# A change to a kernel

A Trainium2 kernel in raw Bass. Each change is traced through the code before it is run; then its result is given, and at the end why.

## The inputs

From the reference program:

~~~python
D_MODEL = 1024
BATCH = 1
SEQ = 512
DEPTH = 1
HEAD_DIM = 64
MIX_WIDTH = D_MODEL
A_WIDTH = D_MODEL // 4
A_HEADS = A_WIDTH // HEAD_DIM
A_DK = HEAD_DIM
A_DV = HEAD_DIM
B_WIDTH = D_MODEL // 2
B_BLOCKS = B_WIDTH // HEAD_DIM
B_CONV = 4
LRU_C = 8.0
C_WIDTH = MIX_WIDTH - A_WIDTH - B_WIDTH
C_HEADS = C_WIDTH // HEAD_DIM
C_DV = HEAD_DIM
C_DK = C_DV // 2
C_GATE_RANK = 16
C_GATE_NORM = 16.0
CHUNK = 64
D_FF = 2688
FFN_CONV = 3
EPS = 1e-6
F_FLOOR = 1e-20
IN_SIZES = (A_HEADS * A_DK, A_HEADS * A_DK, A_HEADS * A_DV, A_HEADS * A_DV,
            B_WIDTH, B_WIDTH,
            C_HEADS * C_DK, C_HEADS * C_DK, C_WIDTH, C_WIDTH, C_GATE_RANK)
IN_SPLITS = tuple(int(s) for s in np.cumsum(IN_SIZES)[:-1])
IN_COLS = int(sum(IN_SIZES))
DEPTH_2 = 2
Q_BLOCK = 128
N_MIXERS = 2
DIFF_HEADS = 8
DIFF_HEAD_DIM = D_MODEL // (2 * DIFF_HEADS)
SB_HEADS = 16
SB_HEAD_DIM = D_MODEL // SB_HEADS
N_GROUPS = 4
EXPERTS_PER_GROUP = 8
N_EXPERTS = N_GROUPS * EXPERTS_PER_GROUP
def setup_inputs(seed=0):
    out = dict(first_inputs(seed))
    for name, value in second_inputs(seed + 1).items():
        if name != "x":
            out[name + "_2"] = value
    return out
def setup_inputs(seed=0):
    import zlib
    import numpy as np
    out = dict(_drawn_inputs(seed))
    spreads = {}
    factors = {'rg_b_a': 4.77,
     'rg_b_x': 3.14,
     'gla_b_gate': 3.288,
     'gla_norm': 2.746,
     'norm1_g_2': 4.777,
     'norm2_g_2': 3.682,
     'diff_lambda_q2_2': 4.326,
     'diff_lambda_k2_2': 8.0,
     'diff_subln_g_2': 6.368,
     'router_group_b_2': 6.657,
     'router_expert_b_2': 7.187,
     'final_norm_g_2': 2.954}
    for name, (base, spread) in spreads.items():
        noise = np.random.default_rng([zlib.crc32(name.encode()), seed]).standard_normal(out[name].shape)
        drawn = base * np.exp(spread * noise) if base else spread * noise
        out[name] = jnp.asarray(drawn.astype(out[name].dtype))
    for name, factor in factors.items():
        out[name] = (out[name] * factor).astype(out[name].dtype)
    return out
~~~

## The kernel

This version passes the check below. Parts that the changes do not touch are left out, as marked.

~~~python
from contextlib import ExitStack, contextmanager
import concourse.bass as bass
from concourse import mybir
ALU = mybir.AluOpType
ACT = mybir.ActivationFunctionType
AX_X = mybir.AxisListType.X
F32 = mybir.dt.float32
I32 = mybir.dt.int32
U8 = mybir.dt.uint8
P = 128
T = 512
TT = T // P
D = 1024
KD = D // P
# ... lines 15 to 21 left out
RANK = 16
# ... lines 23 to 28 left out
DIFF_HEADS, SB_HEADS = 8, 16
# ... lines 30 to 39 left out
RING = 6
SLOT_F = KD * 512
# ... lines 42 to 56 left out
def rows_strided(w):
    return w.rearrange("(p k) n -> p k n", p=P)
def rows_tiled(w):
    return w.rearrange("(k p) n -> p k n", p=P)
class Piece:
    def __init__(self, loads, group, used, used_at):
        self.loads, self.group, self.used, self.used_at = loads, group, used, used_at
class Stream:
    def __init__(self, kit, landed):
        self.kit, self.landed, self.pieces, self.count, self.at = kit, landed, [], [0] * RING, []
    def add(self, loads, group, used, used_at):
        slot = len(self.pieces) % RING
        self.count[slot] += 16 * len(loads)
        self.at.append(self.count[slot])
        self.pieces.append(Piece(loads, group, used, used_at))
        return len(self.pieces) - 1
    def view(self, n, chunks=KD, cols=512):
        flat = self.kit.ring[:, n % RING, 0:chunks * cols]
        return flat.rearrange("p (k n) -> p k n", k=chunks)
    def wait(self, eng, n):
        eng.wait_ge(self.landed[n % RING], self.at[n])
    def load(self, sp, n):
        if n >= RING:
            before = self.pieces[n - RING]
            sp.wait_ge(self.kit.used[before.group][before.used], before.used_at)
        for dst, src in self.pieces[n].loads:
# ... lines 83 to 89 left out
NORM_COUNTS = {"sq_act": 2, "sq_dve": 2, "var": 1, "root": 1, "rstd_set": 1, "xn_act": 2, "xn_dve": 2, "turned": KD,
               "hT_act": KD // 2, "hT_dve": KD // 2}
ROW_NORM_COUNTS = {"sq_act": TT, "var": 1, "root": 1, "rstd_set": 1, "normed": TT}
def norm_scalar(act, k, s, x_ready):
# ... lines 94 to 102 left out
    for c in range(1, KD, 2):
        s.after(act, "turned", c + 1)
        act.activation(k.hT[:, c, :], k.ps[:, c, :], ACT.Identity, bias=s.shift(c), scale=s.gain(c)).then_inc(s.sems["hT_act"], 1)
def norm_vector(dve, k, s, x_ready, gains_ready):
# ... lines 107 to 119 left out
    for c in range(0, KD, 2):
        s.after(dve, "turned", c + 1)
        dve.tensor_scalar(k.hT[:, c, :], k.ps[:, c, :], s.gain(c), s.shift(c), ALU.mult, ALU.add).then_inc(s.sems["hT_dve"], 1)
def norm_tensor(pe, k, s):
    for tt in range(TT):
        s.after(pe, "xn_act" if tt % 2 else "xn_dve", tt // 2 + 1)
        for c in range(KD):
            mm = pe.transpose(k.ps[:, c, tt * P:(tt + 1) * P], k.xn[:, tt, c::KD], k.ident[:, :])
            if tt == TT - 1:
                mm.then_inc(s.sems["turned"], 1)
def hT_ready(eng, s):
    s.after(eng, "hT_act", KD // 2)
    s.after(eng, "hT_dve", KD // 2)
# ... lines 133 to 148 left out
def features(pe, out, w, cols, x, chunks=KD):
    for c in range(chunks):
        mm = pe.matmul(out, w[:, c, cols], x[:, c, :], start=(c == 0), stop=(c == chunks - 1))
    return mm
def tokens(pe, out, x, tt, w, chunks=KD):
    for c in range(chunks):
        mm = pe.matmul(out, x[:, c, tt * P:(tt + 1) * P], w[:, c, :], start=(c == 0), stop=(c == chunks - 1))
    return mm
# ... lines 157 to 162 stand in the diff
    base = 10 * t
    if kind == "turn":
# ... lines 165 to 169 left out
A_UNITS = unit_of(2, "turn")
def tile_units(t):
    pairs = (0,) if t < 2 else (0, 1)
    out = [("turn", 0, 0), ("state", 0, 0)]
    out += [("level", i, pair) for i in range(N_LEVELS) for pair in pairs]
    return out + [("out", 0, pair) for pair in pairs]
class Tile:
    def __init__(self, k, t):
# ... lines 178 to 182 left out
        self.cum = k.lfA[:, t, :] if t < 2 else k.lfC
        self.v = k.VA if t < 2 else k.VC
        self.v0 = t * P if t < 2 else 0
        self.width = self.heads * HEAD
# ... lines 187 to 229 stand in the diff
        if kind == "out":
            return out_pair(tile, pair)
        u = unit_of(t, kind, i, pair)
        if u >= 2:
            pe.wait_ge(s.unit_emptied, u - 1)
        a, b = unit_banks(k, u)
        if kind == "turn":
            pe.wait_ge(s.prep_ready, PREPS * t + 1)
            for c in range(TT - 1):
# ... lines 239 to 245 stand in the diff
        else:
            if i < len(LEVELS):
                pe.wait_ge(s.prep_ready, PREPS * t + 3 + i)
                left = right = k.qk[:, i % 2, :]
            else:
                left, right = tile.key, tile.q
            for n, out in enumerate((a, b)):
                rows = tile.rows(2 * pair + n)
                for c in range(TT):
                    tok = slice(c * P, (c + 1) * P)
                    mm = pe.matmul(out[:, tok], left[rows, tok], right[rows, tok], start=True, stop=True)
        mm.then_inc(s.unit_done, 1)
    def out_pair(tile, pair):
# ... lines 259 to 265 stand in the diff
        for c in range(TT):
            head = 2 * t if t < 2 else 2 * pair
            col = c % 2 * 256 + head * HEAD
            out = k.ps[:, 2 + c // 2, col:col + P]
            if c:
                pe.matmul(out, k.q0[:, t % 2, c * P:(c + 1) * P], k.st(t, c - 1)[:, pair * P:(pair + 1) * P],
                          start=True, stop=False, skip_group_check=True)
            for n in range(2):
                v = tile.v[:, c, (head + n) * HEAD:(head + n + 1) * HEAD]
                mm = pe.matmul(out[:, n * HEAD:(n + 1) * HEAD], k.scores(t, 2 * pair + n)[:, c * P:(c + 1) * P], v,
                               start=(c == 0), stop=True, skip_group_check=True)
        mm.then_inc(s.out_done, 1)
    def turn_outputs(ready, emptied, at):
        pe.wait_ge(ready, 1)
        for f in range(2):
# ... lines 281 to 299 stand in the diff
    pe.wait_ge(s.bd_landed, 16 * 4)
    for t in range(B_TILES):
        for g in range(2):
            j = B_GATE_JOB + 2 * t + g
            free(j)
# ... lines 305 to 329 stand in the diff
    pe.wait_ge(s.A_emptied, 2)
    pe.wait_ge(s.C_emptied, 2)
    pe.wait_ge(s.oT_pool, B_TILES)
    pe.wait_ge(s.unit_emptied, UNITS)
    pe.wait_ge(s.main_emptied, JOBS_1)
    for half in range(2):
        n = k.w_out_piece + half
        k.stream1.wait(pe, n)
        for tt in range(TT):
            bank = 4 * half + tt
            tokens(pe, k.ps[:, bank, :], k.oT, tt, k.w(n)).then_inc(s.w_out_done, 1)
def first_block_scalar(act, k):
# ... lines 342 to 348 stand in the diff
        elif j < 4:
            act.activation(k.lfA[:, j - 2, :], bank, ACT.Sigmoid)
            ins = act.activation(k.keyA[:, j - 2, :], bank, ACT.Sigmoid, scale=-1.0)
        elif j < 8:
            act.copy(k.VA[:, j - 4, 0:256], bank[:, 0:256])
            ins = act.activation(k.VA[:, j - 4, 256:512], bank[:, 256:512], ACT.Silu)
        elif j < 12:
            ins = act.copy(k.xb[:, j - 8, B_TAPS - 1:], bank)
        elif j < 16:
            if j == 12:
                act.wait_ge(s.masks_ready, 1)
            ins = act.copy(k.gg[:, j - 12, :], bank)
        elif j == 16:
            ins = act.mul(k.qC, bank, C_DK ** -0.5)
        elif j == 17:
            ins = act.copy(k.kC, bank)
        elif j == 18:
            ins = act.copy(k.lr[:, :], bank[0:RANK, :])
        elif j < GATE_JOB:
            act.copy(k.VC[:, j - 19, 0:256], bank[:, 0:256])
            ins = act.activation(k.VC[:, j - 19, 256:512], bank[:, 256:512], ACT.Silu)
        elif j == GATE_JOB:
            ins = act.activation(k.lfC, bank, ACT.Identity, bias=k.col("gla_b", 0), scale=1.0)
        elif j < ADA_JOB:
            t, g = divmod(j - B_GATE_JOB, 2)
            if g == 0:
                if t == 0:
                    act.wait_ge(s.A_normed, 1)
                ins = act.activation(k.ga[:, t, :], bank, ACT.Sigmoid, bias=k.col("rg_b_a", t), scale=1.0)
            else:
                ins = act.activation(k.xb[:, t, B_TAPS - 1:], bank, ACT.Sigmoid, bias=k.col("rg_b_x", t), scale=1.0)
        else:
            a, kind = divmod(j - ADA_JOB, 2)
            if kind == 0:
                ins = act.copy(k.part[:, :], bank)
            else:
# ... lines 385 to 391 stand in the diff
    def prep(t, kind, i):
        tile = k.tiles[t]
        if kind == "q0":
            act.wait_ge(s.cum_ready, t + 1)
            if t == 2:
                act.wait_ge(s.out_done, 1)
            act.activation(k.q0[:, t % 2, :], tile.cum, ACT.Exp).then_inc(s.exp_ready, 1)
            return
        n = (PREPS - 1) * t + (0 if kind == "kd" else 1 + i)
        act.wait_ge(s.arg_ready, n + 1)
        arg = k.arg[:, n % 2, :]
        act.activation(arg, arg, ACT.Exp).then_inc(s.exp_ready, 1)
# ... lines 404 to 418 left out
    for j in range(9):
        empty(j)
    act.wait_ge(s.f_ready, 1)
    act.activation(k.lfA[:, :, :], k.lfA[:, :, :], ACT.Ln)
    act.activation(k.f2[:, :, :], k.f2[:, :, :], ACT.Ln).then_inc(s.ln_ready, 1)
# ... lines 424 to 438 stand in the diff
    act.wait_ge(s.par_act, 6)
    act.activation(k.f2c, k.f2c, ACT.Ln, bias=k.one_col, scale=1.0).then_inc(s.ln_ready, 1)
    for j in range(B_GATE_JOB, ADA_JOB):
        empty(j)
# ... lines 443 to 453 stand in the diff
                act.wait_ge(s.B_sqrt_used, t - 1)
            act.activation(k.th[:, t % 2, :], k.ga[:, t, :], ACT.Tanh, scale=k.sp8[:, t:t + 1]).then_inc(s.B_tanh, 1)
            act.wait_ge(s.B_tanh, t + 1)
            act.activation(k.ga[:, t, :], k.ga[:, t, :], ACT.Exp, scale=k.sp8n[:, t:t + 1]).then_inc(s.B_a, 1)
        if 0 <= t < B_TILES and step == 1:
# ... lines 459 to 464 left out
def first_block_vector(dve, k, ch):
# ... lines 466 to 477 left out
    dve.reciprocal(k.sp_x[:, :], k.sp_x[:, :]).then_inc(s.sp_recip, 1)
# ... lines 479 to 485 stand in the diff
        ch.after(a)
# ... lines 487 to 496 left out
    def cumulate(t):
        cum = k.tiles[t].cum
        for c in range(TT):
            part = cum[:, c * P:(c + 1) * P]
            ins = dve.tensor_tensor_scan(part, k.ones[:, :], part, 0.0, ALU.mult, ALU.add)
        ins.then_inc(s.cum_ready, 1)
        dve.wait_ge(s.cum_ready, t + 1)
    def prep(t, kind, i):
        tile = k.tiles[t]
        n = (PREPS - 1) * t + (0 if kind == "kd" else 1 + i)
        p = PREPS * t + {"kd": 0, "q0": 1}.get(kind, 2 + i)
        dve.wait_ge(s.exp_ready, p + 1)
        if kind == "kd":
            if t:
                dve.wait_ge(s.unit_done, unit_of(t - 1, "turn") + 1)
            ins = dve.tensor_tensor(k.kd[:, :], tile.key, k.arg[:, n % 2, :], ALU.mult)
        elif kind == "q0":
            q0 = k.q0[:, t % 2, :]
            ins = dve.tensor_tensor(q0, q0, tile.q, ALU.mult)
        else:
            if i >= 2:
                dve.wait_ge(s.unit_done, unit_of(t, "level", i - 2, 1 if t == 2 else 0) + 1)
            elif t:
                dve.wait_ge(s.unit_done, unit_of(t, "turn"))
            seg = {"l": LEVELS[i], "h": 2}
            out = k.qk[:, i % 2, :].rearrange("p (s h l) -> p s h l", **seg)
            e = k.arg[:, n % 2, :].rearrange("p (s h l) -> p s h l", **seg)
            kk = tile.key.rearrange("p (s h l) -> p s h l", **seg)
            qq = tile.q.rearrange("p (s h l) -> p s h l", **seg)
            dve.tensor_tensor(out[:, :, 0, :], kk[:, :, 0, :], e[:, :, 0, :], ALU.mult)
            ins = dve.tensor_tensor(out[:, :, 1, :], qq[:, :, 1, :], e[:, :, 1, :], ALU.mult)
        ins.then_inc(s.prep_ready, 1)
    def empty(t, kind, i=0, pair=0):
        tile = k.tiles[t]
        u = unit_of(t, kind, i, pair)
        assert u == n_units[0]
        n_units[0] += 1
        dve.wait_ge(s.unit_done, u + 1)
        a, b = unit_banks(k, u)
        if kind == "turn":
            if t:
                dve.wait_ge(s.out_done, t)
            ins = dve.tensor_copy(k.kdT[:, :, :].rearrange("p c d -> p (c d)"), a[:, 0:3 * P])
        elif kind == "state":
            for c in range(TT - 1):
                m = ch.mark(dve.memset(k.st(t, c), 0.0))
            ch.after(m)
            for c in range(TT - 1):
                for h in range(tile.heads):
                    own = slice(h * HEAD, (h + 1) * HEAD)
                    r = tile.rows(h)
                    src = (a[r, c * P + h * HEAD:c * P + (h + 1) * HEAD] if t < 2 else
                           (a, b)[c // 2][r, c % 2 * 256 + h * HEAD:c % 2 * 256 + (h + 1) * HEAD])
                    if c == 0:
                        m = dve.tensor_copy(k.st(t, 0)[r, own], src)
                    else:
                        m = dve.scalar_tensor_tensor(out=k.st(t, c)[r, own], in0=k.st(t, c - 1)[r, own], scalar=k.eL[r, c:c + 1],
                                                     in1=src, op0=ALU.mult, op1=ALU.add)
                    if c < TT - 2:
                        m = ch.mark(m)
                if c < TT - 2:
                    ch.after(m)
            ins = m
        else:
            mask = k.masks[:, i, :].unsqueeze(1).to_broadcast([P, TT, P])
            if i == 0 and pair == 0 and t:
                dve.wait_ge(s.out_done, t)
            if i == 0 and t == 0:
                dve.wait_ge(s.masks_ready, 1)
                dve.wait_ge(s.S_clear, 1)
            if i:
                dve.wait_ge(s.unit_emptied, u if t < 2 else u - 1)
            for n, bank in enumerate((a, b)):
                sc = k.scores(t, 2 * pair + n)
                ins = dve.copy_predicated(sc.rearrange("p (c i) -> p c i", c=TT), mask, bank.rearrange("p (c i) -> p c i", c=TT))
        ins.then_inc(s.unit_emptied, 1)
    def attend(t):
        cumulate(t)
        prep(t, "kd", 0)
        dve.wait_ge(s.exp_ready, PREPS * t + 2)
        ends = k.q0[:, t % 2, :].rearrange("p (c i) -> p c i", c=TT)[:, :, P - 1]
        ch.link(dve.tensor_copy(k.eL[:, :], ends))
        prep(t, "q0", 0)
        prep(t, "level", 0)
        prep(t, "level", 1)
        empty(t, "turn")
        empty(t, "state")
        for i in range(N_LEVELS):
            for pair in range(1 if t < 2 else 2):
                empty(t, "level", i, pair)
            if i + 2 < len(LEVELS):
                prep(t, "level", i + 2)
            if t == 2 and i in (2, 4, 5, 7):
# ... lines 590 to 596 stand in the diff
        ch.link(dve.tensor_tensor(gi, a, a, ALU.mult))
        ch.link(dve.scalar_tensor_tensor(out=th, in0=gi, scalar=1.0, in1=th, op0=ALU.add, op1=ALU.mult))
# ... lines 599 to 613 left out
        dve.tensor_tensor(k.onorm[:, :, :], k.onorm[:, :, :], v[:, :, 256:512], ALU.mult).then_inc(normed, 1)
    attend(0)
# ... lines 616 to 622 stand in the diff
        for tap in range(B_TAPS - 1):
            ins = dve.scalar_tensor_tensor(out=out, in0=k.xb[:, t, tap:tap + T], scalar=k.col("rg_w", tap * B_TILES + t),
# ... lines 625 to 629 left out
    ch.link(dve.tensor_scalar(k.lfC, k.lfC, 0.0, 1.0 / GATE_NORM, ALU.min, ALU.mult))
    ch.link(dve.scalar_tensor_tensor(out=k.lfC, in0=k.f2c, scalar=-1.0 / GATE_NORM, in1=k.lfC, op0=ALU.mult, op1=ALU.add))
# ... lines 632 to 635 left out
    head_norm(1, k.VC, s.C_normed)
# ... lines 637 to 643 left out
def first_block_gpsimd(pool, k):
# ... lines 645 to 647 left out
    def prep(t, kind, i):
        tile = k.tiles[t]
        n = (PREPS - 1) * t + (0 if kind == "kd" else 1 + i)
        if n >= 2:
            t2, m = divmod(n - 2, PREPS - 1)
            pool.wait_ge(s.prep_ready, PREPS * t2 + (1 if m == 0 else 2 + m))
        arg = k.arg[:, n % 2, :]
        if kind == "kd":
            pool.wait_ge(s.cum_ready, t + 1)
            c = tile.cum.rearrange("p (c i) -> p c i", c=TT)
            ins = pool.tensor_tensor(arg.rearrange("p (c i) -> p c i", c=TT), c[:, :, P - 1:P].to_broadcast([P, TT, P]), c, ALU.subtract)
        else:
            half = LEVELS[i]
            c = tile.cum.rearrange("p (s h l) -> p s h l", h=2, l=half)
            out = arg.rearrange("p (s h l) -> p s h l", h=2, l=half)
            mid = c[:, :, 0, half - 1:half].to_broadcast([P, T // (2 * half), half])
            pool.tensor_tensor(out[:, :, 0, :], mid, c[:, :, 0, :], ALU.subtract)
# ... lines 665 to 671 stand in the diff
        e, x, y, z = k.sp_e, k.sp_x, k.sp_y, k.sp_z
        pool.wait_ge(s.sp_recip, 1)
# ... lines 674 to 682 left out
        ch.link(pool.tensor_tensor(y[:, :], y[:, :], z[:, :], ALU.add))
        ch.link(pool.tensor_scalar(k.sp8[:, :], y[:, :], LRU_C, None, ALU.mult))
# ... lines 685 to 691 stand in the diff
    pool.wait_ge(s.unit_done, A_UNITS)
    pool.wait_ge(s.prep_ready, 2 * PREPS)
    pool.memset(k.bd[:, :, :, :], 0.0).then_inc(s.bd_clear, 1)
    pool.wait_ge(s.bd_clear, 1)
    for g, w in enumerate((k.rg_w_a, k.rg_w_x)):
# ... lines 697 to 703 stand in the diff
        pool.wait_ge(s.B_scan, t + 1)
# ... lines 705 to 709 left out
DOWN_CHUNKS = [(0, 8), (8, 8), (16, 5)]
def ffn_tensor(pe, k):
    s = k.s
    hT_ready(pe, k.norms[1])
    for c in range(FFN_PIECES):
        cols = len(gate_tiles(c)) * P
        for val in range(2):
            n = k.ffn_piece + 2 * c + val
            k.stream1.wait(pe, n)
            for g in gate_tiles(c):
                if g >= 4:
                    pe.wait_ge(s.ffn_val_out if val else s.ffn_gate_out, g - 3)
                mm = features(pe, k.ps[:, 4 * val + g % 4, :], k.stream1.view(n, cols=cols),
                              slice(g % 4 * P, (g % 4 + 1) * P), k.hT)
# ... lines 724 to 726 left out
    for half in range(2):
        for r, (c0, nc_) in enumerate(DOWN_CHUNKS):
            n = k.down_piece + 3 * half + r
            k.stream1.wait(pe, n)
            w = k.stream1.view(n, chunks=nc_)
            for tt in range(TT):
# ... lines 733 to 737 left out
                elif tt == TT - 1:
# ... lines 739 to 780 left out
def qkv_tensor(pe, k, a):
    for j in range(QKV_JOBS):
        n = a.first_piece + j // 4
        if j % 4 == 0:
            a.stream.wait(pe, n)
# ... lines 786 to 789 left out
        bank = k.ps[:, j % 4, :]
        if j < 16:
            mm = features(pe, bank, a.stream.view(n), slice(j % 4 * P, (j % 4 + 1) * P), k.hT)
        else:
            mm = tokens(pe, bank, k.hT, j % 4, a.stream.view(n))
# ... lines 795 to 809 left out
def out_proj_tensor(pe, k, a):
    for half in range(2):
        n = a.first_piece + 6 + half
        a.stream.wait(pe, n)
        for tt in range(TT):
            tokens(pe, k.ps[:, 4 * half + tt, :], k.oT, tt, a.stream.view(n)).then_inc(a.out, 1)
def out_proj_vector(dve, k, a, gate, tmp):
    dve.wait_ge(a.gate_ready, 1)
    for half in range(2):
        for tt in range(TT):
            j = 4 * half + tt
            dve.wait_ge(a.out, j + 1)
            cols = slice(half * 512, (half + 1) * 512)
            dve.tensor_tensor(tmp[:, j % 2, :], k.ps[:, j, :], gate[:, cols], ALU.mult).then_inc(a.gated, 1)
            dve.wait_ge(a.gated, j + 1)
            dve.tensor_tensor(k.x[:, tt, cols], k.x[:, tt, cols], tmp[:, j % 2, :], ALU.add).then_inc(a.x_ready, 1)
DIFF_UNITS = DIFF_HEADS * TT
def diff_tensor(pe, k, a):
    def scores(i):
        h, qt = divmod(i, TT)
        if i >= 2:
            pe.wait_ge(a.biased, 2 * i - 2)
        for m in range(2):
            r = slice(m * HEAD, (m + 1) * HEAD)
# ... lines 834 to 836 left out
    def turn(i):
        pe.wait_ge(a.weighed, i + 1)
        if i >= 2:
            pe.wait_ge(a.turned_out, i - 1)
        for kt in range(i % TT + 1):
            cols = slice(kt * P, (kt + 1) * P)
            mm = pe.transpose(k.ps[:, 4 + i % 2, cols], k.sm[:, i % 2, 0, cols], k.ident[:, :])
        mm.then_inc(a.turned, 1)
    def values(i):
        h, qt = divmod(i, TT)
        pe.wait_ge(a.turned_out, i + 1)
        if h >= 2 and qt == 0:
            pe.wait_ge(a.oT_out, h - 1)
        for kt in range(qt + 1):
            mm = pe.matmul(k.ps[:, 6 + h % 2, qt * P:(qt + 1) * P], k.aT[:, i % 2, kt * P:(kt + 1) * P],
                           k.v[:, kt, h * P:(h + 1) * P], start=(kt == 0), stop=(kt == qt))
        mm.then_inc(a.valued, 1)
    def turn_head(h):
        pe.wait_ge(a.head_normed, h + 1)
        for tt in range(TT):
            mm = pe.transpose(k.ps[:, 6 + h % 2, tt * P:(tt + 1) * P], k.hd[:, tt * P:(tt + 1) * P], k.ident[:, :])
# ... lines 858 to 872 stand in the diff
        if i < DIFF_UNITS:
            kw = (i % TT + 1) * P
# ... lines 875 to 879 left out
        if 1 <= i <= DIFF_UNITS:
# ... lines 881 to 898 left out
def diff_vector(dve, k, a, ch):
    slopes = head_slopes()
    def front(i):
        h, qt = divmod(i, TT)
# ... lines 903 to 934 left out
    for i in range(DIFF_UNITS + 3):
        if i < DIFF_UNITS:
            front(i)
        if 1 <= i <= DIFF_UNITS:
# ... lines 939 to 943 left out
def sb_cols(kt, frm=None):
    frm = kt if frm is None else frm
    return slice(SB_AT[kt] + (frm - kt) * P, SB_AT[kt] + (TT - kt) * P)
def sb_tensor(pe, k, a):
    z, between = k.ps[:, 0:3, :].rearrange("p b n -> p (b n)"), k.ps[:, 3:6, :].rearrange("p b n -> p (b n)")
    def scores(h):
        if h:
            pe.wait_ge(a.log_sig, h)
        r = slice(h % 2 * HEAD, (h % 2 + 1) * HEAD)
# ... lines 953 to 956 left out
    def sums(h):
# ... lines 958 to 960 left out
        for kt in range(TT):
            for st in range(kt, TT):
                lhs = k.later[:, :] if st == kt else k.ones[:, :]
                mm = pe.matmul(between[:, sb_cols(kt, st)], lhs, k.sp[:, sb_cols(st)],
                               start=(st == kt), stop=(st == TT - 1))
        mm.then_inc(a.summed, 1)
    def values(h):
        pe.wait_ge(a.a_masked, h + 1)
        if h % 2 == 0 and h >= 4:
            pe.wait_ge(a.oT_out, h // 2 - 1)
        out = k.ps[h % 2 * HEAD:(h % 2 + 1) * HEAD, 6 + h // 2 % 2, :]
        for kt in range(TT):
            mm = pe.matmul(out[:, kt * P:T], k.v[:, kt, h * HEAD:(h + 1) * HEAD], k.tt[:, h % 2, sb_cols(kt)],
                           start=(kt == 0), stop=(kt == TT - 1))
        mm.then_inc(a.valued, 1)
    pe.wait_ge(a.proj_act, QKV_JOBS // 2)
    pe.wait_ge(a.proj_dve, QKV_JOBS // 2)
    for h in range(SB_HEADS + 2):
# ... lines 979 to 982 left out
        if h >= 2:
            values(h - 2)
# ... lines 985 to 1035 left out
def router_tensor(pe, k, m):
    hT_ready(pe, m.norm)
    pe.wait_ge(m.router_landed, 64)
    for tt in range(TT):
        for c in range(KD):
            mm = pe.matmul(k.ps[:, 0, tt * 36:(tt + 1) * 36], k.hT[:, c, tt * P:(tt + 1) * P], k.rw[:, c, :],
                           start=(c == 0), stop=(c == KD - 1))
# ... lines 1043 to 1049 left out
        mm = pe.matmul(k.ps[:, 2, 0:E], k.ones[:, :], k.sel[:, src, :], start=(src == 0), stop=(src == TT - 1))
    mm.then_inc(m.ranked, 1)
def router_vector(dve, k, m, ch):
    f = k.route
    def first_of(out, values, top, order, n, scratch):
        ch.link(dve.tensor_tensor(scratch, values, top.to_broadcast([P, TT, n]), ALU.is_equal))
        ch.link(dve.tensor_tensor(scratch, scratch, order.unsqueeze(1).to_broadcast([P, TT, n]), ALU.mult))
# ... lines 1057 to 1122 left out
def moe_sync(sp, k, m):
    n = pair_count(sp, k, m)
    sp.wait_ge(m.scattered, 16 * 2 * TT)
    with sp.Fori(0, n) as i:
# ... lines 1127 to 1130 left out
        for kind, (w, landed, used) in enumerate(((m.w_gate, m.gate_landed, m.gated), (m.w_up, m.up_landed, m.upped),
                                                  (m.w_down, m.down_landed, m.downed))):
            sp.wait_ge(used, i + 1)
# ... lines 1134 to 1137 left out
def moe_tensor(pe, k, m):
# ... lines 1139 to 1142 left out
    with pe.Fori(0, n) as i:
# ... lines 1144 to 1166 left out
        for half in range(2):
            for c in range(KH):
                for b, slots in enumerate(halves):
# ... lines 1170 to 1173 left out
def moe_scalar(act, k, m):
# ... lines 1175 to 1177 left out
    with act.Fori(0, n) as i:
        act.wait_ge(m.x_turned, i + 2)
        act.wait_ge(m.upped, i + 1)
        for c in range(KD // 2):
# ... lines 1182 to 1195 left out
def moe_vector(dve, k, m):
# ... lines 1197 to 1199 left out
    with dve.Fori(0, n) as i:
        dve.wait_ge(m.x_turned, i + 2)
        dve.wait_ge(m.upped, i + 1)
        for c in range(KD // 2, KD):
# ... lines 1204 to 1240 left out
PARAM_AT = {name: sum(n for _, n in PARAM_ROWS[:i]) for i, (name, _) in enumerate(PARAM_ROWS)}
# ... lines 1242 to 1244 left out
def make_constants(pool, k, ch):
# ... lines 1246 to 1255 left out
    for i, half in enumerate(LEVELS):
# ... lines 1257 to 1265 left out
    it = k.iota_i
    for c0, cn, step, base in ((0, GROUPS, -1, GROUPS), (4, E, -1, E), (36, 8, BLOCK, 0), (44, PAIRS, 2, 0), (68, MAX_BLOCKS, 1, 0)):
        ins = pool.iota(it[:, c0:c0 + cn], pattern=[[step, cn]], base=base, channel_multiplier=0)
    ch.link(ins)
    pool.tensor_copy(k.iota[:, :], it[:, :]).then_inc(s.iota_ready, 1)
    pool.wait_ge(s.iota_ready, 1)
    pool.memset(k.S[:, :, :], 0.0).then_inc(s.S_clear, 1)
def parameters_vector(dve, k):
    s = k.s
    dve.wait_ge(s.ident_ready, 1)
    dve.tensor_reduce(k.four[:, :], k.ident[:, 0:P:32], AX_X, ALU.add).then_inc(s.four_ready, 1)
    dve.wait_ge(s.rows_turned, 1)
    dve.tensor_copy(k.cols[:, :], k.ps[:, 0, 0:PARAMS]).then_inc(s.cols_ready, 1)
# ... lines 1279 to 1295 left out
def modulation_gpsimd(pool, k):
    s = k.s
    pool.wait_ge(s.row_out, 16 * ADA_PIECES)
    for l in range(2):
        for i, v in enumerate((0, 1, 3, 4)):
# ... lines 1301 to 1333 left out
def place(k, nc, ctx):
    def sb(name, shape, dt=F32):
        return ctx.enter_context(nc.sbuf_tensor(name, shape, dt))
# ... lines 1337 to 1339 left out
    k.hT = sb("hT", [P, KD, T])
    k.oT = k.hT
    arena = sb("arena", [P, ARENA])
    k.ps = ctx.enter_context(nc.psum_tensor("ps", [P, 8, 512], F32))
# ... lines 1344 to 1353 left out
    k.ident, k.ones, k.before = sb("ident", [P, P]), sb("ones", [P, P]), sb("before", [P, P])
    k.masks = sb("masks", [P, N_LEVELS, P], U8)
    k.cols = sb("cols", [P, PARAMS])
    k.col = lambda name, i: k.cols[:, PARAM_AT[name] + i:PARAM_AT[name] + i + 1]
    k.cols_of = lambda name: k.cols[:, PARAM_AT[name]:PARAM_AT[name] + dict(PARAM_ROWS)[name]]
    k.gains = sb("gains", [P, 6, KD])
    k.mod, k.modb = sb("mod", [P, 2, 4, KD]), at(16500, 8, KD).rearrange("p (l v) k -> p l v k", l=2)
# ... lines 1361 to 1369 left out
    k.cvec, k.cond, k.four = sb("cvec", [P, KD]), sb("cond", [P, KD, 32]), sb("four", [P, 1])
    k.gate_up, k.normw = sb("gate_up", [RANK, P]), sb("normw", [P, 512])
# ... lines 1372 to 1378 left out
    k.qA, k.S_late, k.keyA, k.lfA, k.VA = at(0, 2, T), at(0, 2, T), at(1024, 2, T), at(2048, 2, T), at(3072, TT, 512)
    k.bd = at(1024, 8, P).rearrange("p (g t) c -> p g t c", g=2)
    k.ga = at(3072, B_TILES, T)
    k.qC, k.kC, k.lfC, k.VC = at(5120, T), at(5632, T), at(6144, T), at(6656, TT, 512)
    k.xb, k.xc, k.gg = at(8704, B_TILES, T + B_TAPS - 1), at(10764, B_TILES, T), at(12812, B_TILES, T)
# ... lines 1384 to 1390 stand in the diff
    k.iota_i = at(14860, 68 + MAX_BLOCKS).bitcast(I32)
    k.scores = lambda t, h: k.S[:, h % 2, :] if t < 2 or h < 2 else k.S_late[:, h - 2, :]
# ... lines 1393 to 1395 left out
    k.q, k.k, k.v = at(0, KD, T), at(4096, KD, T), at(8192, TT, D)
# ... lines 1397 to 1403 left out
    k.xg, k.xT, k.sg, k.hid, k.hTt, k.ys = (at(8192, D), at(9216, KD, P), at(10240, HID), at(10752, HID), at(11264, KH, P),
# ... lines 1405 to 1417 left out
    k.rw = at(off, KD, 36)
    off += KD * 36
# ... lines 1420 to 1429 left out
def part(nc):
    before = nc.snapshot_sems()
# ... lines 1432 to 1439 left out
def piece(st, src, c0, n, at=0, width=512, chunks=KD):
    view = st.view(len(st.pieces), chunks, width)
    return view[:, :, at:at + n], src[:, :, c0:c0 + n]
def plan_first_block(k, w):
# ... lines 1444 to 1457 stand in the diff
    k.ffn_piece = len(st.pieces)
    for c in range(FFN_PIECES):
        tiles = gate_tiles(c)
        n = len(tiles) * P
        for name, used in (("ffn_w_gate", "ffn_gate"), ("ffn_w_val", "ffn_val")):
            st.add([piece(st, rows_strided(w[name][0]), c * 512, n, 0, n)], s, used, tiles[-1] + 1)
    k.down_piece = len(st.pieces)
    down = rows_tiled(w["ffn_w_down"][0])
    for half in range(2):
        for r, (c0, n) in enumerate(DOWN_CHUNKS):
            used = ("down_done", TT * (half + 1)) if r == len(DOWN_CHUNKS) - 1 else ("down_piece_used", 2 * half + r + 1)
            st.add([piece(st, down[:, c0:c0 + n, :], half * 512, 512, chunks=n)], s, *used)
def plan_attention(st, a, w_in, w_out):
    for n in range(6):
        st.add([piece(st, rows_strided(w_in), n * 512, 512)], a, "proj", 4 * (n + 1))
    for half in range(2):
        st.add([piece(st, rows_tiled(w_out), half * 512, 512)], a, "out", TT * (half + 1))
def first_block(nc, k, w):
    s = k.s = Kit()
    (s.S_clear, s.four_ready, s.ident_ready, s.pads_ready, s.masks_ready, s.iota_ready, s.pool_chain, s.dve_chain,
     s.rows_landed, s.rows_turned, s.cols_ready, s.lam_landed, s.lam_prod, s.lam_sum, s.lam_exp, s.lam_diff,
     s.lam_ready, s.gains_landed, s.cond_landed, s.small_landed, s.x_landed, s.main_done, s.main_emptied,
     s.unit_done, s.unit_emptied, s.out_done, s.out_turned, s.par_act, s.par_pool, s.sp_recip, s.lb_arg,
     s.cond_ready, s.f_ready, s.ln_ready, s.cum_ready, s.arg_ready, s.exp_ready, s.prep_ready, s.A_normed,
# ... lines 1482 to 1484 left out
     s.down_done, s.x2_ready, s.zero_ready, s.slots_clear, s.mod_landed, s.mod_steps, s.mod_ready, s.gain_landed) = semaphores(
        nc, "", """S_clear four_ready ident_ready pads_ready masks_ready iota_ready pool_chain dve_chain rows_landed
        rows_turned cols_ready lam_landed lam_prod lam_sum lam_exp lam_diff lam_ready gains_landed
        cond_landed small_landed x_landed main_done main_emptied unit_done unit_emptied out_done out_turned
        par_act par_pool sp_recip lb_arg cond_ready f_ready ln_ready cum_ready arg_ready exp_ready
# ... lines 1490 to 1493 left out
    k.used["first"] = {"main_done": s.main_done, "w_out_done": s.w_out_done, "ffn_gate": s.ffn_gate, "ffn_val": s.ffn_val,
                       "down_piece_used": s.down_piece_used, "down_done": s.down_done}
    s.osq, s.ovar, s.oroot = ([nc.alloc_semaphore(name=f"{n}{i}") for i in range(2)] for n in ("osq", "ovar", "oroot"))
    k.norms, (last,) = norm_group(nc, k, "first_", 2, 1)
    for i, n in enumerate(k.norms):
# ... lines 1499 to 1507 left out
    with nc.Block() as block:
        @block.sync
        def _(sp):
            sp.dma_start(k.x, w["x"][0].rearrange("(t p) d -> p t d", p=P)).then_inc(s.x_landed, 16)
            for n in range(k.diff_piece + RING):
                k.stream1.load(sp, n)
        @block.gpsimd
        def _(pool):
            first_block_gpsimd(pool, k)
            pool.wait_ge(s.prep_ready, 3 * PREPS)
# ... lines 1518 to 1529 left out
        def _(act):
# ... lines 1531 to 1534 left out
            for i, name in enumerate(("norm_mix", "norm_ffn")):
                act.dma_start(k.gains[:, i, :], w[name][0].rearrange("(p k) -> p k", p=P)).then_inc(s.gains_landed, 16)
            for l in range(2):
                for i, name in enumerate(("norm1_g", "norm2_g")):
                    act.dma_start(k.gains[:, 2 + 2 * l + i, :], w[name][l].rearrange("(p k) -> p k", p=P)).then_inc(s.gains_landed, 16)
            for i, name in enumerate(("q1", "k1", "q2", "k2")):
                act.dma_start(k.lvec[:, i:i + 1], w["lambda_" + name][0].rearrange("(d a) -> d a", a=1)).then_inc(s.lam_landed, 16)
            act.dma_start(k.gate_up[:, :], w["gla_w_gate_up"][0]).then_inc(s.small_landed, 16)
            act.dma_start(k.normw[:, 0:256], w["hgrn_norm"].to_broadcast([P, 256])).then_inc(s.small_landed, 16)
            act.dma_start(k.normw[:, 256:512], w["gla_norm"].to_broadcast([P, 256])).then_inc(s.small_landed, 16)
# ... lines 1545 to 1551 left out
            row_norm_scalar(act, k, last, x2)
# ... lines 1553 to 1560 left out
        def _(dve):
# ... lines 1562 to 1568 left out
            row_norm_vector(dve, k, last, x2, k.gain_1, k.x)
def second_block_layer(nc, k, w, out, l):
    s, a, m = Kit(), Kit(), Kit()
    k.s, a.stream, a.first_piece = s, (k.stream1, k.stream2)[l], (k.diff_piece, 0)[l]
# ... lines 1573 to 1583 left out
    k.used[("diff", "sb")[l]] = {"proj": a.proj, "out": a.out}
# ... lines 1585 to 1592 left out
    (norm1, m.norm), (last,) = norm_group(nc, k, f"layer{l}_", 2, 1)
    a.norm = norm1
    for v, n in enumerate((norm1, m.norm)):
# ... lines 1596 to 1604 left out
    with nc.Block() as block:
        @block.sync
        def _(sp):
# ... lines 1608 to 1614 left out
            else:
                last.after(sp, "normed", TT)
# ... lines 1617 to 1619 left out
        def _(pool):
            if l == 0:
                distances_gpsimd(pool, k)
                a.norm.after(pool, "turned", KD)
# ... lines 1624 to 1641 left out
        def _(act):
# ... lines 1643 to 1646 left out
            act.dma_start(k.rw[:, :, 0:GROUPS], rows_strided(w["router_group_w"][l])).then_inc(m.router_landed, 16)
            act.dma_start(k.rw[:, :, GROUPS:36], rows_strided(w["router_expert_w"][l])).then_inc(m.router_landed, 16)
# ... lines 1649 to 1653 left out
            if l == 1:
                row_norm_scalar(act, k, last, after_moe)
# ... lines 1656 to 1683 left out
def two_block_kernel(nc, w, out):
    with ExitStack() as ctx:
# ... lines 1686 to 1692 left out
        k.used = {}
        k.stream1, k.stream2 = (Stream(k, [ctx.enter_context(nc.semaphore(f"ring{i}_{n}")) for n in range(RING)]) for i in range(2))
# ... lines 1695 to 1739 left out
~~~

## The check

Each version is built for the chip and then run in the instruction-level simulator with its race detector on. The run must end, and the outputs must be finite and agree with the reference within bounds. A version can fail by a data race, a semaphore race, a deadlock, NaN or inf, wrong values, a read of memory that it has not written, or a refusal by the build. The simulator fills memory that was never written with NaN and refuses most reads of bytes that still belong to an earlier tile.

## Change 1, to the kernel above

~~~diff
--- before.py
+++ after.py
@@ -157,6 +157,17 @@
 GATE_JOB, B_GATE_JOB, ADA_JOB = 23, 24, 32
 ADA_PIECES = 24
 JOBS_1 = ADA_JOB + 2 * ADA_PIECES
+EARLY_JOB = 11
+EARLY_ADA = GATE_JOB - EARLY_JOB
+LATE_JOB = ADA_JOB + 2 * EARLY_ADA
+def job_order():
+    order = list(range(EARLY_JOB))
+    for n in range(EARLY_ADA):
+        order += [EARLY_JOB + n, ADA_JOB + 2 * n, ADA_JOB + 2 * n + 1]
+    return order + list(range(GATE_JOB, ADA_JOB)) + list(range(LATE_JOB, JOBS_1))
+JOB_POSITION = {j: n for n, j in enumerate(job_order())}
+def job_count(j):
+    return JOB_POSITION[j] + 1
 PREPS = 2 + len(LEVELS)
 N_LEVELS = len(LEVELS) + 1
 def unit_of(t, kind, i=0, pair=0):
@@ -187,43 +198,43 @@
     def rows(self, h):
         return slice(h * self.dk, (h + 1) * self.dk)
 def main_bank(k, j):
-    return k.ps[:, j % 2, :]
+    return k.ps[:, JOB_POSITION[j] % 2, :]
 def unit_banks(k, u):
     b = 4 + 2 * (u % 2)
     return k.ps[:, b, :], k.ps[:, b + 1, :]
 def first_block_tensor(pe, k):
     s = k.s
     def free(j):
-        if j >= 2:
-            pe.wait_ge(s.main_emptied, j - 1)
+        if job_count(j) > 2:
+            pe.wait_ge(s.main_emptied, job_count(j) - 2)
     def w_in_job(j):
         free(j)
         bank = main_bank(k, j)
+        n = k.w_in_piece[j]
         if j < 4:
             if j == 0:
-                k.stream1.wait(pe, 0)
-            mm = features(pe, bank, k.w(0), slice(j * P, (j + 1) * P), k.hT)
+                k.stream1.wait(pe, n)
+            mm = features(pe, bank, k.w(n), slice(j * P, (j + 1) * P), k.hT)
         elif j < 8:
             if j == 4:
-                k.stream1.wait(pe, 1)
-            mm = tokens(pe, bank, k.hT, j - 4, k.w(1))
+                k.stream1.wait(pe, n)
+            mm = tokens(pe, bank, k.hT, j - 4, k.w(n))
         elif j < 16:
-            n = 2 if j < 12 else 3
             if j % 4 == 0:
                 k.stream1.wait(pe, n)
             mm = features(pe, bank, k.w(n), slice(j % 4 * P, (j % 4 + 1) * P), k.hT)
         elif j < 19:
             if j == 16:
-                k.stream1.wait(pe, 4)
-            w = k.stream1.view(4, cols=2 * P + RANK)
+                k.stream1.wait(pe, n)
+            w = k.stream1.view(n, cols=2 * P + RANK)
             if j < 18:
                 mm = features(pe, bank, w, slice((j - 16) * P, (j - 15) * P), k.hT)
             else:
                 mm = features(pe, bank[0:RANK, :], w, slice(2 * P, 2 * P + RANK), k.hT)
         else:
             if j == 19:
-                k.stream1.wait(pe, 5)
-            mm = tokens(pe, bank, k.hT, j - 19, k.w(5))
+                k.stream1.wait(pe, n)
+            mm = tokens(pe, bank, k.hT, j - 19, k.w(n))
         mm.then_inc(s.main_done, 1)
     def unit(t, kind, i, pair):
         tile = k.tiles[t]
@@ -239,7 +250,7 @@
                 mm = pe.transpose(a[:, c * P:(c + 1) * P], k.kd[:, c * P:(c + 1) * P], k.ident[:, :])
         elif kind == "state":
             pe.wait_ge(s.unit_emptied, u)
-            pe.wait_ge(s.main_emptied, 8 if t < 2 else GATE_JOB)
+            pe.wait_ge(s.main_emptied, job_count(7 if t < 2 else GATE_JOB - 1))
             for c in range(TT - 1):
                 out = a[:, c * P:(c + 1) * P] if t < 2 else (a, b)[c // 2][:, c % 2 * 256:c % 2 * 256 + 256]
                 mm = pe.matmul(out, k.kdT[:, c, :], tile.v[:, c, tile.v0:tile.v0 + tile.width], start=True, stop=True)
@@ -259,7 +270,7 @@
         t = tile.t
         u = unit_of(t, "level", N_LEVELS - 1, pair)
         pe.wait_ge(s.unit_emptied, u + 1)
-        pe.wait_ge(s.main_emptied, 8 if t < 2 else GATE_JOB)
+        pe.wait_ge(s.main_emptied, job_count(7 if t < 2 else GATE_JOB - 1))
         if t == 2 and pair == 0:
             pe.wait_ge(s.A_normed, 1)
             pe.wait_ge(s.A_emptied, 2)
@@ -281,19 +292,37 @@
             for tt in range(TT):
                 mm = pe.transpose(k.ps[:, 2 + f, tt * P:(tt + 1) * P], k.onorm[:, tt, f * P:(f + 1) * P], k.ident[:, :])
             mm.then_inc(s.out_turned, 1)
+    def modulate(j):
+        a, last = divmod(j - ADA_JOB, 2)
+        free(j)
+        if last:
+            pe.wait_ge(s.main_emptied, job_count(j - 1))
+            pe.matmul(main_bank(k, j)[0:1, :], k.four[:, :], k.part[:, :], start=True, stop=True).then_inc(s.main_done, 1)
+            return
+        n = k.ada_piece[a]
+        k.stream1.wait(pe, n)
+        for c in range(KD):
+            g = c % 4
+            mm = pe.matmul(main_bank(k, j)[32 * g:32 * g + 32, :], k.cond[:, c, :], k.w(n)[:, c, :],
+                           start=(c < 4), stop=(c >= 4), skip_group_check=True)
+        mm.then_inc(s.main_done, 1)
     hT_ready(pe, k.norms[0])
-    for j in range(11):
+    for j in range(EARLY_JOB):
         w_in_job(j)
+    pe.wait_ge(s.cond_ready, 1)
+    pe.wait_ge(s.four_ready, 1)
     todo = [(t, *u) for t in (0, 1) for u in tile_units(t)]
-    for j in range(11, GATE_JOB):
+    for j in range(EARLY_JOB, GATE_JOB):
         w_in_job(j)
         for u in todo[:2]:
             unit(*u)
         todo = todo[2:]
+        modulate(ADA_JOB + 2 * (j - EARLY_JOB))
+        modulate(ADA_JOB + 2 * (j - EARLY_JOB) + 1)
     for u in todo:
         unit(*u)
     free(GATE_JOB)
-    pe.wait_ge(s.main_emptied, 19)
+    pe.wait_ge(s.main_emptied, job_count(18))
     pe.wait_ge(s.small_landed, 48)
     pe.matmul(main_bank(k, GATE_JOB), k.gate_up[:, :], k.lr[:, :], start=True, stop=True).then_inc(s.main_done, 1)
     turn_outputs(s.A_normed, s.A_emptied, 0)
@@ -305,25 +334,11 @@
             pe.wait_ge(s.conv_ready, t + 1)
             pe.matmul(main_bank(k, j), k.bd[:, g, t, :], k.xc[:, t, :], start=True, stop=True).then_inc(s.main_done, 1)
     todo = [(2, *u) for u in tile_units(2)]
-    pe.wait_ge(s.cond_ready, 1)
-    pe.wait_ge(s.four_ready, 1)
-    for a in range(ADA_PIECES):
-        j = ADA_JOB + 2 * a
-        free(j)
-        n = k.ada_piece + a
-        k.stream1.wait(pe, n)
-        for c in range(KD):
-            g = c % 4
-            mm = pe.matmul(main_bank(k, j)[32 * g:32 * g + 32, :], k.cond[:, c, :], k.w(n)[:, c, :],
-                           start=(c < 4), stop=(c >= 4), skip_group_check=True)
-        mm.then_inc(s.main_done, 1)
-        if a >= 2 and todo:
-            unit(*todo.pop(0))
-        free(j + 1)
-        pe.wait_ge(s.main_emptied, j + 1)
-        pe.matmul(main_bank(k, j + 1)[0:1, :], k.four[:, :], k.part[:, :], start=True, stop=True).then_inc(s.main_done, 1)
-        if a >= 2 and todo:
-            unit(*todo.pop(0))
+    for a in range(EARLY_ADA, ADA_PIECES):
+        for j in (ADA_JOB + 2 * a, ADA_JOB + 2 * a + 1):
+            modulate(j)
+            if todo:
+                unit(*todo.pop(0))
     for u in todo:
         unit(*u)
     turn_outputs(s.C_normed, s.C_emptied, 1)
@@ -342,7 +357,7 @@
     s = k.s
     items = [("kd", 0), ("q0", 0)] + [("level", i) for i in range(len(LEVELS))]
     def empty(j):
-        act.wait_ge(s.main_done, j + 1)
+        act.wait_ge(s.main_done, job_count(j))
         bank = main_bank(k, j)
         if j < 2:
             ins = act.copy(k.qA[:, j, :], bank)
@@ -385,7 +400,7 @@
                 if a:
                     act.wait_ge(s.row_out, 16 * a)
                 act.copy(k.row[:, :], bank[0:1, :]).then_inc(s.main_emptied, 1)
-                act.wait_ge(s.main_emptied, j + 1)
+                act.wait_ge(s.main_emptied, job_count(j))
                 act.dma_start(k.mod_dram[a:a + 1, :], k.row[:, :]).then_inc(s.row_out, 16)
                 return
         ins.then_inc(s.main_emptied, 1)
@@ -424,15 +439,19 @@
     todo = [(t, *it) for t in (0, 1) for it in items]
     for j in range(9, GATE_JOB):
         empty(j)
-        for it in todo[:2]:
-            prep(*it)
-        todo = todo[2:]
+        if j >= EARLY_JOB - 1:
+            for it in todo[:2]:
+                prep(*it)
+            todo = todo[2:]
+        if j >= EARLY_JOB:
+            empty(ADA_JOB + 2 * (j - EARLY_JOB))
+            empty(ADA_JOB + 2 * (j - EARLY_JOB) + 1)
     head_norm(2, 0)
     empty(GATE_JOB)
     for f in range(2):
         act.wait_ge(s.out_turned, f + 1)
         act.copy(k.oT[:, f, :], k.ps[:, 2 + f, :]).then_inc(s.A_emptied, 1)
-    act.wait_ge(s.main_emptied, GATE_JOB + 1)
+    act.wait_ge(s.main_emptied, job_count(GATE_JOB))
     act.activation(k.f2c, k.lfC, ACT.Abs).then_inc(s.par_act, 1)
     act.wait_ge(s.par_act, 5)
     act.activation(k.f2c, k.f2c, ACT.Exp, scale=-1.0).then_inc(s.par_act, 1)
@@ -443,11 +462,13 @@
     for t in range(B_TILES):
         act.activation(k.gg[:, t, :], k.gg[:, t, :], ACT.Gelu_apprx_tanh).then_inc(s.gelu_ready, 1)
     todo = [(2, *it) for it in items]
-    for j in range(ADA_JOB, JOBS_1):
+    prep(*todo.pop(0))
+    prep(*todo.pop(0))
+    for j in range(LATE_JOB, JOBS_1):
         empty(j)
-        if todo and j > ADA_JOB + 1:
+        if todo:
             prep(*todo.pop(0))
-        t, step = divmod(j - (ADA_JOB + 12), 3)
+        t, step = divmod(j - (LATE_JOB + 7), 3)
         if 0 <= t < B_TILES and step == 0:
             act.wait_ge(s.par_pool, 1)
             if t >= 2:
@@ -479,7 +500,7 @@
     dve.wait_ge(s.par_act, 4)
     dve.tensor_copy(k.cond[:, :, :], k.cvec[:, :].unsqueeze(2).to_broadcast([P, KD, 32])).then_inc(s.cond_ready, 1)
     for t in range(A_TILES):
-        dve.wait_ge(s.main_emptied, 3 + t)
+        dve.wait_ge(s.main_emptied, job_count(2 + t))
         f = k.lfA[:, t, :]
         a = ch.mark(dve.tensor_scalar(f, f, k.lb1[:, t:t + 1], k.lb[:, t:t + 1], ALU.mult, ALU.add))
         ch.mark(dve.tensor_scalar(k.keyA[:, t, :], k.keyA[:, t, :], k.lb1[:, t:t + 1], None, ALU.mult))
@@ -590,7 +611,7 @@
                 recur((2, 4, 5, 7).index(i))
     def recur(t):
         gi, a, th, xc = k.xb[:, t, B_TAPS - 1:], k.ga[:, t, :], k.th[:, t % 2, :], k.xc[:, t, :]
-        dve.wait_ge(s.main_emptied, B_GATE_JOB + 2 * t + 2)
+        dve.wait_ge(s.main_emptied, job_count(B_GATE_JOB + 2 * t + 1))
         m = ch.mark(dve.tensor_tensor(xc, gi, xc, ALU.mult))
         dve.wait_ge(s.B_a, t + 1)
         ch.after(m)
@@ -616,7 +637,7 @@
     attend(1)
     head_norm(0, k.VA, s.A_normed)
     for t in range(B_TILES):
-        dve.wait_ge(s.main_emptied, 9 + t)
+        dve.wait_ge(s.main_emptied, job_count(8 + t))
         dve.wait_ge(s.pads_ready, 1)
         out = k.xc[:, t, :]
         ch.link(dve.tensor_scalar(out, k.xb[:, t, 3:3 + T], k.col("rg_w", 3 * B_TILES + t), k.col("rg_b", t), ALU.mult, ALU.add))
@@ -665,7 +686,7 @@
             ins = pool.tensor_tensor(out[:, :, 1, :], c[:, :, 1, :], mid, ALU.subtract)
         ins.then_inc(s.arg_ready, 1)
     def gate_gain(v, cols, at):
-        pool.wait_ge(s.main_emptied, at)
+        pool.wait_ge(s.main_emptied, job_count(at))
         pool.tensor_tensor(v[:, :, 256:512], v[:, :, 256:512], cols.unsqueeze(1).to_broadcast([P, TT, 256]), ALU.mult)\
             .then_inc(s.gw_ready, 1)
     def softplus():
@@ -685,7 +706,7 @@
         pool.tensor_scalar(k.sp8n[:, :], y[:, :], -LRU_C, None, ALU.mult).then_inc(s.par_pool, 1)
     softplus()
     pool.wait_ge(s.small_landed, 48)
-    gate_gain(k.VA, k.normw[:, 0:256], 8)
+    gate_gain(k.VA, k.normw[:, 0:256], 7)
     for t in (0, 1):
         for kind, i in [("kd", 0)] + [("level", i) for i in range(len(LEVELS))]:
             prep(t, kind, i)
@@ -697,7 +718,7 @@
         for b in range(2):
             rows = slice(b * HEAD, (b + 1) * HEAD)
             pool.dma_start(k.bd[rows, g, :, rows], w[0].rearrange("(t b) i j -> b i t j", b=2)[b]).then_inc(s.bd_landed, 16)
-    gate_gain(k.VC, k.normw[:, 256:512], GATE_JOB)
+    gate_gain(k.VC, k.normw[:, 256:512], GATE_JOB - 1)
     for kind, i in [("kd", 0)] + [("level", i) for i in range(len(LEVELS))]:
         prep(2, kind, i)
     for t in range(B_TILES):
@@ -858,15 +879,15 @@
         mm.then_inc(a.head_turned, 1)
     pe.wait_ge(a.proj_act, QKV_JOBS // 2)
     pe.wait_ge(a.proj_dve, QKV_JOBS // 2)
-    for i in range(DIFF_UNITS + 4):
+    for i in range(DIFF_UNITS + 5):
         if i < DIFF_UNITS:
             scores(i)
-        if 1 <= i <= DIFF_UNITS:
-            turn(i - 1)
         if 2 <= i <= DIFF_UNITS + 1:
-            values(i - 2)
-        if i >= 7 and (i - 7) % TT == 0:
-            turn_head((i - 7) // TT)
+            turn(i - 2)
+        if 3 <= i <= DIFF_UNITS + 2:
+            values(i - 3)
+        if i >= 8 and (i - 8) % TT == 0:
+            turn_head((i - 8) // TT)
     pe.wait_ge(a.oT_out, DIFF_HEADS)
 def diff_scalar(act, k, a):
     for i in range(DIFF_UNITS + 5):
@@ -1384,7 +1405,7 @@
     k.S = at(14860, 2, T)
     k.onorm, k.th, k.part = at(15884, TT, 256), at(15884, 2, T), at(16908, T)
     k.f2c = k.th[:, 0, :]
-    k.lr = k.part[0:RANK, :]
+    k.lr = k.lfC[0:RANK, :]
     k.row = at(17420, 512)[0:1, :]
     k.st = lambda t, c: at(3584 + c * P, P, base=xbuf) if t < 2 else at((3584, 3840, 2048)[c], 2 * P, base=xbuf)
     k.rows, k.mask_f = at(17420, P), at(12812, N_LEVELS, P)
@@ -1444,14 +1465,23 @@
     s, st = "first", k.stream1
     k.w = st.view
     w_in = rows_strided(w["w_in"][0])
-    for n, used in enumerate((4, 8, 12, 16)):
-        st.add([piece(st, w_in, 512 * n, 512)], s, "main_done", used)
-    st.add([piece(st, w_in, 2048, 256, 0, 272), piece(st, w_in, 2816, RANK, 256, 272)], s, "main_done", 19)
-    st.add([piece(st, w_in, 2304, 512)], s, "main_done", 23)
-    k.ada_piece = len(st.pieces)
-    for a in range(ADA_PIECES):
-        l, c = divmod(a, ADA_PIECES // 2)
-        st.add([piece(st, rows_strided(w["ada_w"][l]), c * 512, 512)], s, "main_done", ADA_JOB + 2 * a + 1)
+    k.w_in_piece, k.ada_piece = {}, {}
+    for j in job_order():
+        n = len(st.pieces)
+        if j in (0, 4, 8, 12):
+            st.add([piece(st, w_in, 128 * j, 512)], s, "main_done", job_count(j + 3))
+            k.w_in_piece.update({j + i: n for i in range(4)})
+        elif j == 16:
+            st.add([piece(st, w_in, 2048, 256, 0, 272), piece(st, w_in, 2816, RANK, 256, 272)], s, "main_done", job_count(18))
+            k.w_in_piece.update({j + i: n for i in range(3)})
+        elif j == 19:
+            st.add([piece(st, w_in, 2304, 512)], s, "main_done", job_count(22))
+            k.w_in_piece.update({j + i: n for i in range(4)})
+        elif j >= ADA_JOB and j % 2 == ADA_JOB % 2:
+            a = (j - ADA_JOB) // 2
+            l, c = divmod(a, ADA_PIECES // 2)
+            st.add([piece(st, rows_strided(w["ada_w"][l]), c * 512, 512)], s, "main_done", job_count(j))
+            k.ada_piece[a] = n
     k.w_out_piece = len(st.pieces)
     for half in range(2):
         st.add([piece(st, rows_tiled(w["w_out"][0]), half * 512, 512)], s, "w_out_done", TT * (half + 1))
~~~

### Trace

1. Hunks in order.
- Constants: EARLY_JOB=11, EARLY_ADA=12, LATE_JOB=56; `job_order`, `JOB_POSITION`, `job_count` are new.
- `main_bank`: the PSUM bank (0 or 1) now follows position.
- `free`, `w_in_job`: waits on `main_emptied` by position; pieces come from `k.w_in_piece`.
- "state" and `out_pair`: the `main_emptied` thresholds become `job_count`.
- Tensor queue: new `modulate(j)`; twelve modulation pairs move in among jobs 11..22; the late loop covers a=12..23.
- Scalar `empty`: `main_done` and row waits by position.
- Scalar early loop: preps start at j=10, and the modulation empties follow them.
- Scalar late loop: two preps come ahead of it; the tanh/exp steps start at LATE_JOB+7.
- Vector and gpsimd: `main_emptied` thresholds go through `job_count`.
- `diff_tensor`: `turn`, `values`, `turn_head` each one trip later.
- `k.lr` moves from `k.part` to `k.lfC[0:RANK, :]`.
- Plan: pieces are laid out in job order.

2. Positions. Jobs 0..10 sit at 0..10. For n=0..11, job 11+n is at 11+3n, its modulation jobs 32+2n and 33+2n at 12+3n and 13+3n. The last trip is 22→44, 54→45, 55→46. Then 23→47, 24..31→48..55, 56..79 unchanged. That is a permutation of 80.

3. Do the scalar empties follow that order? Trips give 9, 10, 11, 32, 33, 12, 34, 35 and so on, then GATE_JOB, the B gates, LATE_JOB on. They do, so a count on `main_emptied` identifies its job.

4. Ring. Pieces: p0=j0, p1=j4, p2=j8, p3=ada0, p4=j12, p5=ada1, p6..p8=ada2..4, p9=j16, p10=ada5, p13=j19, p17=ada11, p18..29=ada12..23, p30 and p31=`w_out`. Could an in-order load block an earlier need? p10 waits `main_done` 24 (job 15 done); every position up to 26 uses pieces up to p9. p15 waits 33 (job 18), and ada9 is at 39. p19 waits 45 (job 22), and ada13 is a late job. The loads always run ahead, and the total of 30 pieces before `w_out` is unchanged.

5. `k.lr` in `lfC`: written by the job 18 empty, read by the GATE_JOB matmul behind `pe.wait_ge(s.main_emptied, job_count(18))`. It is overwritten by the GATE_JOB empty only after that matmul's `main_done`. The move is needed, since `part` (16908..17420) is now written from job 32 on. Words 17420.. are shared by `row` and `rows`; the readers of `rows` are in left-out lines.

6. Does the interleaving of three queues still make progress? How many levels are there? `recur` needs i=7 for its fourth tile, so N_LEVELS is at least 8. The scan restarts every 128 tokens, and with halvings from 64 to 1 there are 7 LEVELS; thus PREPS=9 and a tile with t<2 has 11 units.
Scalar preps, two per trip from j=10: j=10 kd, q0; 11 l0, l1; 12 l2, l3; 13 l4, l5; 14 l6 and kd of tile 1.
Tensor units, two per trip from j=11: 11 turn, state; 12 l0, l1; 13 l2, l3; 14 l4, l5; 15 l6, l7; 16 out and turn of tile 1.

7. Trip j=11. "state" waits `unit_emptied` 1. The vector queue empties the turn after prep level 1, which needs `exp_ready` 4. The scalar queue issues that at j=11, ahead of `empty(32)`. The wait is met, and `modulate(33)` then gets job 32's empty.

8. Trip j=13. Scalar l4 needs `arg_ready` 6; gpsimd waits on `prep_ready` for level 2, whose vector prep waits `unit_done` of l0, issued at j=12. l5 likewise rests on l1. Both are met, so trip 13 ends.

9. Trip j=14, scalar side. `empty(14)` brings `main_emptied` to 21. Prep l6 (n=7) is met through l4's prep, which needs unit l2 from j=13. Next comes kd of tile 1: n=8, `act.wait_ge(s.arg_ready, n + 1)` asks 9. On gpsimd that increment lies behind `pool.wait_ge(s.cum_ready, t + 1)`, that is `cum_ready` 2. Only `cumulate(1)` gives it, as the first call inside `attend(1)`, and the vector code reads `attend(0)` then `attend(1)`.

10. What does `attend(0)` need to end? Its loop runs i=0..7 through `empty(t, "level", i, pair)`, which opens with `dve.wait_ge(s.unit_done, u + 1)`. For l7 u=9, so `unit_done` 10 is needed. The tensor queue issues l6 and l7 at j=15.

11. Trip j=14, tensor side. `w_in_job(14)`, l4, l5, then `modulate(38)` at position 21: `free` asks 20, which is met, and its matmuls take `main_done` to 22. Then `modulate(39)`: `if last:` `pe.wait_ge(s.main_emptied, job_count(j - 1))` asks 22. The 22nd increment is the scalar `empty(38)`, which stands after the two preps of trip 14. The scalar queue is held in the second prep at `main_emptied` 21.

12. The ring of waits: tensor at `modulate(39)` waits for scalar `empty(38)`; scalar at kd(1) waits for gpsimd `arg_ready` 9; gpsimd waits for vector `cum_ready` 2; vector waits for `unit_done` for l6/l7 of tile 0; those are behind `modulate(39)` on the tensor queue. Each of these queues issues its instructions in program order and none past a blocking wait, so nothing else can raise any of the four.

13. Is the old code held by the same wait? There kd(1) fell at j=13 after `empty(13)`, `main_emptied` 14. `free(15)` asked 14, so the tensor queue reached job 15 and its units l6, l7 with no wait on scalar between. The old slack of two banks sufficed; the new wait on job 38 removes it.

14. Remaining places. `gate_gain` with 7 and GATE_JOB-1 gives the same jobs as before. `recur` asks `job_count(B_GATE_JOB + 2t + 1)`, the same values as before. The late loop's `LATE_JOB + 7` steps and the shifted `diff_tensor` trips come after the stall. The vector waits around `k.sm` are left out; nothing there is reached first.

15. Weighing. The layout and ring counts close. The wait cycle of step 12 holds on every schedule, since it depends on program order and semaphore counts alone. No race or unwritten read is seen in the printed lines before it. The forecast is that the run stops in the first block at trip j=14 with tensor, scalar, gpsimd and vector queues waiting on each other.

Verdict before the run: it deadlocks (chance of passing: 4 in 100).

### Result

The version deadlocked.

~~~text
DeadlockException: Deadlock detected!
simulate(): machine quiescent with 54 timeline(s) still parked — deadlock:
  core 0 I-1271: parked on SemWait { wait: SyncWait { sync_type: semaphore, id: 134, ant_name: Some("main_emptied"), wait_mode: sem_ge_imm, wait_value: Some(22), wait_reg: None }, receive_overhead_ns: 29 }
  core 0 I-2803: parked on SemWait { wait: SyncWait { sync_type: semaphore, id: 135, ant_name: Some("unit_done"), wait_mode: sem_ge_imm, wait_value: Some(9), wait_reg: None }, receive_overhead_ns: 11 }
  core 0 I-304: parked on SemWait { wait: SyncWait { sync_type: semaphore, id: 146, ant_name: Some("cum_ready"), wait_mode: sem_ge_imm, wait_value: Some(2), wait_reg: None }, receive_overhead_ns: 35 }
[cut]
~~~

## Trying a fix

Step 12 names this ring: `main_emptied` 22 is the tensor queue in `modulate(39)`, `cum_ready` 2 is gpsimd at kd of tile 1, and `unit_done` 9 is vector at l6 of tile 0, one unit before step 10's 10. The rest is cut.

~~~diff
--- before.py
+++ after.py
@@ -441,7 +441,8 @@
         empty(j)
         if j >= EARLY_JOB - 1:
-            for it in todo[:2]:
+            now = [it for it in todo[:2] if it[0] == todo[0][0]]
+            for it in now:
                 prep(*it)
-            todo = todo[2:]
+            todo = todo[len(now):]
         if j >= EARLY_JOB:
             empty(ADA_JOB + 2 * (j - EARLY_JOB))
~~~

Trip 14 now issues only l6, so `empty(38)` releases `modulate(39)`. Kd of tile 1 moves to trip 15, where units l6 and l7 stand before `modulate(40)`, so `attend(0)` can end. Tile 1's preps end at trip 19, each ahead of its unit. Counts and buffers stay as they were. The remaining risk is a second fault in the late loop or in the shifted `diff_tensor`, whose partner queues are partly left out. Chance of passing: 80 in 100.

The patched version passed the check.

The run confirms that the cycle is gone and that neither the late loop nor the shifted `diff_tensor` stops this version in the simulator; it was not run on a chip. The patch cures the fault: it takes out one edge of the ring and adds no wait. It gives up the pairing of tile 0's level 6 prep with tile 1's `kd` in one trip. The `diff_tensor` hunk was not tested alone.

## Why change 1 failed

In-order queues joined by semaphores deadlock when a wait leads back to work queued behind it; this follows from the code's waits and queue order. Before the change no tensor wait between level 5 and levels 6 and 7 needed the scalar queue to get past tile 1's `kd` prep. The Trainium skill's page "Debugging Trainium Hangs" lists unsatisfiable waits as a usual cause, so a chip should be expected to hang too (not run).

The trace in hindsight. The forecast was right, by the real cause, and steps 9 to 12 decided it. Vector parks at level 6, the first of the two units that step 12 names.

Step 14 is false where it says that `recur` asks "the same values as before". Before it was 26 + 2t; `job_count(B_GATE_JOB + 2 * t + 1)` gives 50 + 2t. Only the jobs are the same.

Step 6 inferred seven LEVELS, whose definition is left out; the printed `base = 10 * t` and the parked values agree. Step 5 left the readers of `rows` open and step 14 the waits around `k.sm`. The patched version has both unchanged and passes, which settles them for the simulator only.

To carry over. When jobs with waits on another engine are interleaved into a queue, recount for each trip whether that engine can reach the awaited increment, following its own earlier waits through every queue back to work placed behind the new wait.
